# A change to a kernel

A Trainium2 kernel in raw Bass. Each change is traced through the code before it is run; then its result is given, and at the end why.

## The inputs

From the reference program:

~~~python
D_MODEL = 1024
BATCH = 1
SEQ = 512
DEPTH = 2
DEC_BATCH = 8
DEC_SEQ = 4
PAST_LEN = 2048
PAGE_SIZE = 128
N_GLA = (DEPTH + 1) // 2
N_MLA = DEPTH // 2
ALPHA = (2.0 * DEPTH) ** 0.25
BETA = (8.0 * DEPTH) ** -0.25
LN_EPS = 1e-5
RMS_EPS = 1e-6
NEG_INF = -1e30
GLA_HEADS = 4
GLA_DK = D_MODEL // 2 // GLA_HEADS
GLA_DV = D_MODEL // GLA_HEADS
GLA_GATE_RANK = 16
GLA_TAU = 16.0
GLA_CHUNK = 64
GLA_IN = 2 * GLA_HEADS * GLA_DK + 2 * GLA_HEADS * GLA_DV + GLA_GATE_RANK
MLA_HEADS = D_MODEL // 128
MLA_D_NOPE = 128
MLA_D_ROPE = 64
MLA_D_V = 128
MLA_Q_LORA = 3 * D_MODEL // 4
MLA_KV_LORA = D_MODEL // 4
MLA_IN = MLA_Q_LORA + MLA_KV_LORA + MLA_D_ROPE
ROPE_THETA = 10000.0
Q_BLOCK = 128
PEER_HEADS = 8
PEER_N_KEYS = 128
PEER_N_EXPERTS = PEER_N_KEYS ** 2
PEER_TOPK = 16
PEER_D_QUERY = 256
PEER_BLOCK = 128
kernel_name = 'hybrid_gla_mla_peer_step'
~~~

The reference program's inputs, by name, type and shape:

~~~text
x_prompt: float32 [1, 512, 1024]
x_sample: float32 [8, 4, 1024]
c_prompt: float32 [1, 1024]
c_sample: float32 [8, 1024]
cache_ckv: float32 [1, 160, 128, 256]
cache_krope: float32 [1, 160, 128, 64]
state_gla: float32 [1, 8, 4, 128, 256]
page_table: int32 [8, 16]
ada_w: float32 [2, 1024, 6144]
ada_b: float32 [2, 6144]
ln_g: float32 [2, 2, 1024]
ln_b: float32 [2, 2, 1024]
gla_w_in: float32 [1, 1024, 3088]
gla_w_g2: float32 [1, 16, 512]
gla_b_g: float32 [1, 512]
gla_norm_g: float32 [1, 256]
gla_w_o: float32 [1, 1024, 1024]
mla_w_in: float32 [1, 1024, 1088]
mla_g_q: float32 [1, 768]
mla_g_kv: float32 [1, 256]
mla_w_uq: float32 [1, 768, 1536]
mla_w_uk: float32 [1, 256, 8, 128]
mla_w_uv: float32 [1, 256, 8, 128]
mla_w_o: float32 [1, 1024, 1024]
peer_w_q: float32 [2, 1024, 2048]
peer_k1: float32 [2, 128, 128]
peer_k2: float32 [2, 128, 128]
peer_u: float32 [2, 16384, 1024]
peer_v: float32 [2, 16384, 1024]
~~~

## The kernel

This version passes the check below. Parts that the changes do not touch are left out, as marked.

~~~python
import numpy as np
import concourse.bass as bass
from concourse import mybir
from contextlib import ExitStack
F32 = mybir.dt.float32
F32R = mybir.dt.float32r
I32 = mybir.dt.int32
U32 = mybir.dt.uint32
ALU = mybir.AluOpType
ACT = mybir.ActivationFunctionType
AX = mybir.AxisListType.X
P = 128
D = 1024
KC = D // P
SEQ, DEC_B, DEC_T, PAST, PAGE = 512, 8, 4, 2048, 128
NS_TOK = DEC_B * DEC_T
N = SEQ + NS_TOK
HALF = N // 2
TILES = [(i, P) for i in range(SEQ // P)] + [(SEQ // P, NS_TOK)]
NT = len(TILES)
# ... lines 21 to 23 left out
GH, GDK, GDV, GCH, GTAU = 4, 128, 256, 64, 16.0
NCHUNK = SEQ // GCH
MH, QLORA, KVL, DR, DN = 8, 768, 256, 64, 128
QC = QLORA // P
MSCALE = float(DN + DR) ** -0.5
PH, NK, TOPK = 8, 128, 16
TROWS, TCOLS = 4, 4
TCAND = TROWS * TOPK + (TOPK - TROWS) * TCOLS
RING = 8
SLOT = 1024
TPG = 4
# ... lines 35 to 40 stand in the diff
                    ("causal", P), ("causal_s", DEC_T), ("row_start", TOPK)):
        out[name] = (at, n)
# ... lines 43 to 52 left out
    ps, js = p[:NS_TOK], j[:, :NS_TOK]
# ... lines 54 to 74 left out
        self.eng, self.sem, self.n = eng, sem, 0
# ... lines 76 to 83 left out
class Mark:
    def __init__(self, sem, base):
        self.sem, self.base = sem, base
    def __call__(self, n):
        return self.sem, n + self.base
class Ring:
    def __init__(self, buf, landed, used):
        self.buf, self.landed, self.used = buf, landed, used
        self.loaded = self.taken = 0
# ... lines 93 to 97 left out
        self.loaded = n + 1
    def load_loop(self, sp, srcs, first, count):
        base = self.loaded
# ... lines 101 to 106 left out
        self.loaded = base + (count - first) * RING
# ... lines 108 to 110 left out
        self.taken = n + 1
# ... lines 112 to 114 left out
        self.buf, self.width, self.at = buf, width, 0
# ... lines 116 to 129 left out
def cols(tile, np_):
    return slice(tile * P, tile * P + np_)
def build(nc, d):
    ctx = ExitStack()
    with ctx:
        sb = lambda name, w, dt=F32: ctx.enter_context(nc.sbuf_tensor(name, [P, w], dt))
        sem = lambda name: ctx.enter_context(nc.semaphore(name))
        shared = {}
        turns_taken = sem("turns_taken")
# ... lines 139 to 162 stand in the diff
        used = ring.used
        con_in, x_in, stage_over = sem("con_in"), sem("x_in"), sem("stage_over")
        dve_chain = Steps(nc.vector, sem("dve_step"))
        stages, plan = [], [0]
        def reserve(n):
            plan[0] += n
            return plan[0] - n
        def transpose(pe, out, in_):
            return pe.transpose(out, in_, ident[0:in_.shape[0], 0:in_.shape[0]])
# ... lines 172 to 204 left out
        def stage_ada():
# ... lines 206 to 214 left out
            def sp(e):
                e.dma_start(con[:, :], d["con"]).then_inc(con_in, 16)
                e.dma_start(cT, d["cT"]).then_inc(c_in, 16)
                for j in range(RING):
                    ring.load(e, d["ada_w"][j])
                for t, np_ in TILES:
                    e.dma_start(x[0:np_, t, :], d["x"][t * P:t * P + np_, :]).then_inc(x_in, 16)
                ring.load_loop(e, lambda i, j: d["ada_w"][i * RING + j], 1, G6)
            def pool(e):
                e.dma_start(bias[0:NSEQ], d["ada_b"].broadcast_to([NSEQ, G6 * D])).then_inc(bias_in, 16)
                e.wait_ge(row_done, G6 + 2)
                e.dma_start(d["mod"], rows[0:NSEQ]).then_inc(rows_saved, 16)
                e.wait_ge(rows_saved, 16)
            def act(e):
                e.wait_ge(c_in, 16)
                e.activation(condT, cT, ACT.Silu).then_inc(cond_ready, 1)
            def pe(e):
# ... lines 232 to 245 left out
                for l in range(2):
                    for w, q in enumerate((0, 1, 3, 4)):
                        for k in range(KC):
                            o = (w * KC + k) * NSEQ
                            src = (l * 6 + q) * D + k * P
                            mm = transpose(e, ps[:, 4 + l, o:o + NSEQ], rows[0:NSEQ, src:src + P])
                    mm.then_inc(colT_ps, 1)
            def dve(e):
                e.wait_ge(bias_in, 16)
                e.sem_inc(row_done, 2)
                with e.Fori(0, G6 // 2) as i:
                    for u in range(2):
                        e.wait_ge(used, i * 16 + 8 * (u + 1))
                        o = bass.ds((i * 2 + u) * D, D)
                        e.tensor_tensor(rows[0:NSEQ, o], ps[0:NSEQ, 2 * u:2 * u + 2, :].rearrange("p a b -> p (a b)"),
                                        bias[0:NSEQ, o], ALU.add).then_inc(row_done, 1)
                for l in range(2):
                    e.wait_ge(colT_ps, l + 1)
                    v = ps[:, 4 + l, 0:4 * KC * NSEQ].rearrange("p (w r) -> p w r", w=4)
                    o = modT[:, l].rearrange("p w k s -> p w (k s)")
# ... lines 266 to 271 stand in the diff
            xT_ps, hT_done, tmp_done = mark("xT_ps", KC + 1), mark("hT_done", KC), mark("hT_tmp", 2)
            shift, scale = modT[:, l, 2 * which], modT[:, l, 2 * which + 1]
            def sp(e):
                pass
            def pe(e):
                e.wait_ge(x_in, 16 * NT)
# ... lines 278 to 286 left out
            def act(e):
                for k in range(KC):
                    e.wait_ge(*xT_ps(k + 1))
                    e.activation(hT[:, k, 0:SEQ], ps[:, k % 4, :], ACT.Identity,
                                 bias=shift[:, k, 0:1], scale=scale[:, k, 0:1]).then_inc(hT_done.sem, 1)
            def dve(e):
                e.wait_ge(*xT_ps(KC + 1))
                v = ps[:, 4, 0:KC * NS_TOK].rearrange("p (k s t) -> p k s t", k=KC, t=DEC_T)
                spread = lambda m: m[:, :, 1:].unsqueeze(3).broadcast_to([P, KC, DEC_B, DEC_T])
                e.tensor_tensor(tmp, v, spread(scale), ALU.mult).then_inc(tmp_done.sem, 1)
                e.wait_ge(*tmp_done(1))
# ... lines 298 to 307 stand in the diff
            st, mv = A(NT, 2, 6), A(NT, 2)
            rstd, shift = A(NT), A(NT)
            rows_in, z_ready, var_ready, std_ready, coef_ready, x_std, x_gained = (mark(*s) for s in (
                ("gate_rows_in", 64), ("out_gated", 2 * NT), ("var_ready", NT), ("std_ready", NT), ("norm_coef", NT),
                ("x_standard", NT), ("x_gained", NT)))
            tps = mark("y_tok_ps", NT) if yT is not None else None
            out_rows = RowProduct(2, reserve(8)) if w_o is not None else None
            y0 = (l * 6 + (5 if which else 2)) * D
            def sp(e):
                if w_o is not None:
                    for s in range(8):
                        ring.load(e, d[w_o][s])
            def pool(e):
                e.wait_ge(*rows_in(64))
                for t, np_ in TILES:
                    e.wait_ge(*x_gained(t + 1))
                    e.tensor_tensor(x[0:np_, t], x[0:np_, t], lnb[0:np_], ALU.add)
            def pe(e):
                if w_o is not None:
                    for g in range(2):
# ... lines 328 to 330 left out
                        out_rows.group(e, hT, lambda t: (5 * g + t) % 8, bank_free)
                else:
# ... lines 333 to 340 stand in the diff
                e.dma_start(gate[0:NS_TOK, 1], d["mod"][1:NSEQ, y0:y0 + D].unsqueeze(1).broadcast_to(
                    [DEC_B, DEC_T, D])).then_inc(rows_in.sem, 16)
                r = 2 * l + which
                e.dma_start(lng, d["ln_g"][r:r + 1, :].broadcast_to([P, D])).then_inc(rows_in.sem, 16)
                e.dma_start(lnb, d["ln_b"][r:r + 1, :].broadcast_to([P, D])).then_inc(rows_in.sem, 16)
# ... lines 346 to 351 left out
            def dve(e):
                D_ = dve_chain
                gated = [0]
                def residual(t, np_, g):
                    if w_o is not None:
                        out_rows.wait(e, g, t)
                        b = (5 * g + t) % 8
                    else:
                        e.wait_ge(*tps(t + 1))
                        b = 2 * (t % 4) + g
                    i = gated[0]
                    gated[0] += 1
                    c = slice(g * 512, (g + 1) * 512)
                    e.tensor_tensor(z[0:np_, i % 2], ps[0:np_, b, :], gate[0:np_, t // 4, c], ALU.mult).then_inc(z_ready.sem, 1)
# ... lines 366 to 375 left out
                def coefficients(t, np_):
                    r, one = slice(0, np_), slice(t, t + 1)
                    e.wait_ge(*std_ready(t + 1))
                    D_(e.reciprocal(rstd[r, one], rstd[r, one]))
                    e.tensor_scalar(shift[r, one], mv[r, t, 0:1], rstd[r, one], -1.0, ALU.mult, ALU.mult).then_inc(coef_ready.sem, 1)
# ... lines 381 to 397 left out
        def stage_gla():
# ... lines 399 to 418 left out
            rstd = A(GH)
            last, last_s = A(GH, NCHUNK), A(GH, DEC_B)
            base = reserve(24)
# ... lines 422 to 433 stand in the diff
            gate_bank = lambda t: 4 + t % 4
            def sp(e):
                for s in range(24):
                    ring.load(e, d["gla_w"][s])
# ... lines 438 to 737 left out
        def stage_search(l):
# ... lines 739 to 754 left out
            ITEMS = [(g, t, np_) for g in range(4) for t, np_ in TILES]
# ... lines 756 to 761 left out
            def sp(e):
                for s in range(16):
                    ring.load(e, d["peer_wq"][l, s])
# ... lines 765 to 832 left out
            def dve(e):
# ... lines 834 to 850 left out
                def coefficients(n):
                    r, v = slice(0, ITEMS[n][2]), n % 2
                    e.wait_ge(*qstd(n + 1))
                    S_(e.reciprocal(rstd[r, v], rstd[r, v]))
                    e.scalar_tensor_tensor(out=shift[r, v], in0=mv[r, v, :, 0], scalar=-1.0, in1=rstd[r, v],
                                           op0=ALU.mult, op1=ALU.mult).then_inc(qcoef.sem, 1)
# ... lines 857 to 944 left out
                for t, np_ in TILES:
                    v = G[0:np_, t].rearrange("p (h k) -> p h k", h=PH)
                    e.tensor_tensor(gd[0:np_, t].rearrange("p (h k) -> p h k", h=PH), v, v[:, :, 0:1].broadcast_to([np_, PH, TOPK]),
                                    ALU.subtract).then_inc(diff_done.sem, 1)
                for t, np_ in TILES:
                    v = gd[0:np_, t].rearrange("p (h k) -> p h k", h=PH)
                    e.wait_ge(*gexp_done(t + 1))
                    S_(e.tensor_reduce(gs[0:np_, t], v, AX, ALU.add))
# ... lines 953 to 958 stand in the diff
            return sp, pe, act, dve, pool
# ... lines 960 to 970 left out
            return ins
# ... lines 972 to 977 stand in the diff
            cur_done, oh1_done, oh2_done, oh_read, g_out, gated_done = (mark(*s) for s in (
# ... lines 979 to 1013 left out
            def dve(e):
# ... lines 1015 to 1021 stand in the diff
                        e.wait_ge(*oh_read(g + 1))
                        if q % 2 == 0:
# ... lines 1024 to 1055 left out
                    e.dma_start(d["G"][bass.ds(i * 2 + u, 1)].rearrange("b p c -> (b p) c"), gb[:, u]).then_inc(stored[u].sem, 16)
# ... lines 1057 to 1060 left out
        def stage_experts(l):
            A = Arena(arena_buf, exp_w)
            Y = A(KC, N)
            gel = A(2, N)
            gt = A(NBLK, TPG * 32)
            turns = NK // TPG
            base = reserve(turns * RING)
            order = [("u", 0), ("u", 1), ("u", 2), ("u", 3), ("v", 0), ("v", 1), ("v", 2), ("v", 3)]
            assert len(order) == RING and TPG == 4
# ... lines 1070 to 1075 stand in the diff
            dve_parts = (order.index(("v", 1)), order.index(("v", 3)))
            def lo_part(e, i, o, j):
                e.wait_ge(*w_hi_done(i * RING + (o * RING + j + 1)))
                if j in dve_parts or (j - 1) % RING in dve_parts:
                    e.wait_ge(used, i * RING + (o * RING + base + j))
# ... lines 1081 to 1083 left out
                e.tensor_tensor(p[:, 1], ring_buf[:, (base + j) % RING, :], p[:, 0].bitcast(F32), ALU.subtract).then_inc(used, 1)
            def sp(e):
                def src(i, j):
                    kind, tt = order[j]
                    t = i * TPG + tt
# ... lines 1089 to 1095 stand in the diff
                    e.wait_ge(used, i * RING + (o * RING + base + order.index(("u", tt)) + 1))
                    e.wait_ge(*h_read(i * TPG + (o * TPG + tt + 1)))
# ... lines 1098 to 1105 left out
                def output(i, o):
# ... lines 1107 to 1134 left out
                def hi_part(i, o, j):
                    n = base + j
                    e.wait_ge(ring.landed[n % RING], i * 16 + 16 * (o + n // RING + 1))
                    e.activation(parts(*order[j])[:, 0], ring_buf[:, n % RING, :], ACT.Copy).then_inc(w_hi_done.sem, 1)
                def gelu(i, tt):
                    e.wait_ge(*h_ps(i * TPG + (tt + 1)))
                    e.wait_ge(*a_done(i * TPG + (tt + 1)))
                    e.activation(halves(gel[:, tt % 2]), pair(2 * (tt % 2)), ACT.Gelu).then_inc(h_read.sem, 1)
                def a_hi(i, tt):
                    e.wait_ge(*g_mul_done(i * TPG + (tt + 1)))
                    e.activation(aR[:, 0, tt], gel[:, tt % 2], ACT.Copy).then_inc(a_hi_done.sem, 1)
# ... lines 1146 to 1166 left out
                def gates(i, o):
                    src = d["G"].rearrange("b p c -> p b c")[:, :, bass.ds(i * (TPG * 32) + o * (TPG * 32), TPG * 32)]
                    e.dma_start(gt, src).then_inc(g_in.sem, 16)
# ... lines 1170 to 1183 left out
            def dve(e):
                def multiply(i, o, tt):
                    e.wait_ge(*h_read(i * TPG + (o * TPG + tt + 3)))
                    v = lambda a: a.rearrange("p (b n) -> p b n", n=32)
                    g = v(gel[:, tt % 2])
                    e.tensor_tensor(g, g, gt[:, :, tt * 32:(tt + 1) * 32], ALU.mult).then_inc(g_mul_done.sem, 1)
# ... lines 1190 to 1199 stand in the diff
                    multiply(i, o, 1)
                def second_half(i, o):
# ... lines 1202 to 1205 left out
                    for tt in (2, 3):
                        multiply(i, o, tt)
# ... lines 1208 to 1224 stand in the diff
            ckvT, krT = A(2, N), A(N)
# ... lines 1226 to 1239 left out
            ss, var, rstd = A(NT, 3), A(NT, 2), A(NT, 2)
            krr = A(NT, DR)
# ... lines 1242 to 1248 stand in the diff
                    src = d["mla_win"][s]
                    ring.load(e, src if s < 8 else src[:, 0:KC * DR])
# ... lines 1251 to 1285 left out
            def act(e):
                for g in range(2):
                    for t, np_ in TILES:
# ... lines 1289 to 1292 left out
                        if g == 0:
                            e.activation(junk[0:np_], ps[0:np_, b, :], ACT.Square, accum_out=ss[0:np_, t, 0:1]).then_inc(ss_done, 1)
                        else:
                            for w in range(2):
# ... lines 1297 to 1304 stand in the diff
                    e.activation(cqT[:, :, cols(t, np_)], v[:, 0:QC, 0:np_], ACT.Copy)
                    e.activation(ckvT[:, :, cols(t, np_)], v[:, QC:QC + 2, 0:np_], ACT.Copy)
                    e.activation(krT[0:DR, cols(t, np_)], ps[0:DR, 7, 0:np_], ACT.Copy).then_inc(cT_done, 1)
            def dve(e):
# ... lines 1309 to 1311 left out
                for g in range(2):
                    for t, np_ in TILES:
# ... lines 1314 to 1317 left out
                        else:
                            S_(e.tensor_copy(cq[0:np_, t, 512:768], ps[0:np_, b, 0:256]))
                            e.tensor_copy(ckv[0:np_, t], ps[0:np_, b, 256:512]).then_inc(raw_done, 1)
                            S_(e.tensor_tensor(ss[0:np_, t, 0:1], ss[0:np_, t, 0:1], ss[0:np_, t, 1:2], ALU.add))
# ... lines 1322 to 1332 stand in the diff
                    S_(e.scalar_tensor_tensor(out=cq[r, t], in0=cq[r, t], scalar=rstd[r, t, 0:1], in1=gq[r], op0=ALU.mult, op1=ALU.mult))
# ... lines 1334 to 1518 left out
            table_in, new_in = sem("page_table_in"), sem("new_latents_in")
# ... lines 1520 to 1526 stand in the diff
                    for u in (1, 2):
                        front(i, u)
                        back(i, u - 1)
                last = DEC_B // 2 - 1
# ... lines 1531 to 1549 left out
            def pe3(e):
# ... lines 1551 to 1586 left out
                e.wait_ge(s_pT, DEC_B + 1)
# ... lines 1588 to 1594 stand in the diff
                    for v in range(2):
# ... lines 1596 to 1599 left out
                        e.activation(pr[0:32, v, PAST:PAST + DEC_T], sm[0:32, v, 0, 0:DEC_T], ACT.Exp, bias=sm[0:32, v, 1, 0:1], scale=MSCALE,
                                     accum_out=sm[0:32, v, 3, 0:1]).then_inc(s_exp, 1)
            def dve3(e):
# ... lines 1603 to 1657 left out
                v = ps[:, 5, :].rearrange("p (c b h t) -> p c h b t", c=2, b=DEC_B, h=MH)
# ... lines 1659 to 1672 stand in the diff
            stages.append(stage_gates(l))
            stages.append(stage_experts(l))
            stages.append(stage_close(l, 1, yT=Arena(arena_buf, arena_w)(KC, N)))
        peer(0)
# ... lines 1677 to 1683 stand in the diff
                e.dma_start(d["o_y"][t * P:t * P + np_], x[0:np_, t]).then_inc(y_out, 16)
            e.wait_ge(y_out, 16 * NT)
# ... lines 1686 to 1695 left out
        def _(sp):
# ... lines 1697 to 1761 left out
    for name, shape in outs.items():
        d[name] = nc.dram_tensor(name, shape, F32, kind="ExternalOutput").ap()
    d["mod"] = nc.dram_tensor("mod_rows", (NSEQ, 12 * D), F32, kind="Internal").ap()
    d["G"] = nc.dram_tensor("gates_dense", (NBLK, P, NK * 32), F32, kind="Internal").ap()
# ... lines 1766 to 1779 left out
~~~

## The check

Each version is built for the chip and then run in the instruction-level simulator with its race detector on. The run must end, and the outputs must be finite and agree with the reference within bounds. A version can fail by a data race, a semaphore race, a deadlock, NaN or inf, wrong values, a read of memory that it has not written, or a refusal by the build. The simulator fills memory that was never written with NaN and refuses most reads of bytes that still belong to an earlier tile.

## Change 1, to the kernel above

~~~diff
--- before.py
+++ after.py
@@ -35,6 +35,11 @@
 NBLK = N // 32
 OHB = 8
 NPAGE = PAST // PAGE
+PICK = 3
+DENSE = [(0, 0, 3 * P), (3 * P, SEQ, NS_TOK)]
+ND = 3 * P + NS_TOK
+DBLK = ND // 32
+STREAM = 32
 def const_layout():
     at, out = 0, {}
     for name, n in (("ident", P), ("iota", P), ("chunk", P), ("chunk_s", NS_TOK), ("seqsel", DEC_B),
@@ -139,24 +144,35 @@
         def alone(e):
             e.sem_inc(turns_taken, 1)
         def mark(name, per_use):
-            handle, uses = shared.get(name, (None, 0))
+            handle, base = shared.get(name, (None, 0))
             handle = handle or sem(name)
-            shared[name] = (handle, uses + 1)
-            return Mark(handle, uses * per_use)
+            shared[name] = (handle, base + per_use)
+            return Mark(handle, base)
         ring_buf = sb("ring", RING * SLOT)[:, :].rearrange("p (s c) -> p s c", c=SLOT)
         x = sb("x", NT * D)[:, :].rearrange("p (t c) -> p t c", c=D)
-        hT = sb("hT", KC * N)[:, :].rearrange("p (k n) -> p k n", n=N)
+        hT_buf = sb("hT", KC * N)
+        hT = hT_buf[:, :].rearrange("p (k n) -> p k n", n=N)
         modT = sb("modT", 2 * 4 * KC * NSEQ)[:, :].rearrange("p (l w k s) -> p l w k s", l=2, w=4, s=NSEQ)
         lay, ncon = const_layout()
         con = sb("con", ncon)
-        arena_w, exp_w = 34200, 7700
+        arena_w, exp_w, pick_exp_w = 34392, 7700, 11000
         with ExitStack() as over:
             over.enter_context(nc.sbuf_tensor("scratch_head", [P, exp_w], F32))
             r_sb = lambda name, *shape: over.enter_context(nc.sbuf_tensor(name, [P, *shape], F32R))
             hR, aR = r_sb("h_parts", 2, KC, N)[:], r_sb("a_parts", 2, TPG, N)[:]
             uR, vR = r_sb("u_parts", 2, 2, D)[:], r_sb("v_parts", TPG, 2, D)[:]
+        with ExitStack() as over:
+            over.enter_context(nc.sbuf_tensor("scratch_head_d", [P, pick_exp_w], F32))
+            r_sb = lambda name, *shape: over.enter_context(nc.sbuf_tensor(name, [P, *shape], F32R))
+            hD, aD = r_sb("h_parts_d", 2, KC, ND)[:], r_sb("a_parts_d", 2, TPG, ND)[:]
+            uD, vD = r_sb("u_parts_d", 2, 2, D)[:], r_sb("v_parts_d", TPG, 2, D)[:]
         arena_buf = sb("arena", arena_w)
         ps = ctx.enter_context(nc.psum_tensor("ps", [P, 8, 512], F32))
+        pick_u, pick_v = (arena_buf[:, arena_w - w * P:arena_w - (w - 1) * P].bitcast(I32) for w in (3, 2))
+        pick_gate = arena_buf[:, arena_w - P:arena_w]
+        u_rows = nc.dram_tensor("u_rows", (NK * NK, D), F32, kind="Internal").ap()
+        v_rows = d["peer_v"].rearrange("l a (b c) -> (l a b) c", c=D)
+        u_stored = [sem("u_stored0"), sem("u_stored1")]
         K = {name: con[:, a:a + n] for name, (a, n) in lay.items()}
         ident = K["ident"]
         ring = Ring(ring_buf, [sem(f"slot{i}_landed") for i in range(RING)], sem("slots_used"))
@@ -266,6 +282,7 @@
                     e.tensor_copy(o[:, 0:4:2], v[:, 0:4:2]).then_inc(colT_done, 1)
                     e.tensor_scalar(o[:, 1:4:2], v[:, 1:4:2], 1.0, None, ALU.add).then_inc(colT_done, 1)
             return sp, pe, act, dve, pool
+        PICKED = (1,)
         def stage_modulate(l, which):
             A = Arena(arena_buf, arena_w)
             tmp = A(KC, DEC_B, DEC_T)
@@ -298,10 +315,10 @@
                 o = hT[:, :, SEQ:N].rearrange("p k (s t) -> p k s t", t=DEC_T)
                 e.tensor_tensor(o, tmp, spread(shift), ALU.add).then_inc(tmp_done.sem, 1)
             return sp, pe, act, dve, lambda e: None
-        def stage_close(l, which, w_o=None, yT=None):
+        def stage_close(l, which, w_o=None, yT=None, picked=False):
             A = Arena(arena_buf, arena_w)
             if yT is not None:
-                A.at = KC * N
+                A.at = KC * (ND if picked else N)
             gate = A(2, D)
             lng, lnb = A(D), A(D)
             z = A(2, 512)
@@ -333,8 +350,12 @@
                     for t, np_ in TILES:
                         if t == 4:
                             e.wait_ge(*z_ready(2))
+                        if picked and t == PICK:
+                            e.sem_inc(tps.sem, 1)
+                            continue
+                        c = slice(DENSE[1][0], ND) if picked and t > PICK else cols(t, np_)
                         for k in range(KC):
-                            mm = transpose(e, ps[0:np_, 2 * (t % 4) + k // 4, (k % 4) * P:(k % 4 + 1) * P], yT[:, k, cols(t, np_)])
+                            mm = transpose(e, ps[0:np_, 2 * (t % 4) + k // 4, (k % 4) * P:(k % 4 + 1) * P], yT[:, k, c])
                         mm.then_inc(tps.sem, 1)
             def act(e):
                 e.dma_start(gate[:, 0], d["mod"][0:1, y0:y0 + D].broadcast_to([P, D])).then_inc(rows_in.sem, 16)
@@ -422,12 +443,14 @@
             vr = RowProduct(4, base + 8)
             small_in = sem("gla_small_in")
             qk_done, gl_ps, gl_done = sem("qk_done"), sem("gl_ps"), sem("gl_done")
-            g_ps, lsp_done, g_done = sem("g_ps"), sem("lsp_done"), sem("g_done")
-            B_ps, B_done, D_done, exp_done, kd_done = sem("B_ps"), sem("B_done"), sem("D_done"), sem("exp_done"), sem("kd_done")
-            vr_done, ket_ps, ket_done = sem("vr_done"), sem("ket_ps"), sem("ket_done")
-            att_ps, att_done, ds_ps, ds_done = sem("att_ps"), sem("att_done"), sem("ds_ps"), sem("ds_done")
-            o_ps, o_read, ovar, ostd, on_done, oT_ps, oT_done = (sem(s) for s in (
-                "o_ps", "o_read", "o_var", "o_std", "on_done", "oT_ps", "oT_done"))
+            first = lambda name, n: mark(name, n).sem
+            g_ps, lsp_done, g_done = first("g_ps__dot_done", NT), first("lsp_done__coef_ready", NT), first("g_done__acc_done", NT)
+            B_ps, B_done, D_done, exp_done, kd_done = first("B_ps__dots_gelu", NT), sem("B_done"), sem("D_done"), sem("exp_done"), sem("kd_done")
+            vr_done, ket_ps, ket_done = sem("vr_done"), first("ket_ps__v_hi", NT), first("ket_done__u_lo", NT)
+            att_ps, att_done, ds_ps, ds_done = first("att_ps__v_lo", NT), first("att_done__u_turned", NT), sem("ds_ps"), sem("ds_done")
+            o_ps = sem("o_ps")
+            o_read, ovar, ostd, on_done, oT_ps, oT_done = (first(s, NT) for s in (
+                "o_read__xrow_done", "o_var__rms_var", "o_std__rms_std", "on_done__smp_uv_ps", "oT_ps__smp_uv", "oT_done__xrow_ps"))
             S0_in, qsel_done, kem_done, s_out = [sem("S0_in0"), sem("S0_in1")], sem("qsel_done"), sem("kem_done"), [sem("S_out0"), sem("S_out1")]
             sp_out, state_zero = sem("gla_state_out"), sem("att_zero")
             bank_vr = lambda g, t: (5 * g + t) % 8
@@ -953,6 +976,11 @@
                     S_(e.reciprocal(gs[0:np_, t], gs[0:np_, t]))
                     e.tensor_tensor(G[0:np_, t].rearrange("p (h k) -> p h k", h=PH), v, gs[0:np_, t].unsqueeze(2).broadcast_to([np_, PH, TOPK]),
                                     ALU.mult).then_inc(gates_done.sem, 1)
+                if l in PICKED:
+                    e.scalar_tensor_tensor(out=pick_u, in0=E1[:, PICK], scalar=float(NK), in1=E2[:, PICK], op0=ALU.mult, op1=ALU.add)
+                    S_(e.tensor_scalar(gd[:, 0], E1[:, PICK], float(l * NK), float(NK), ALU.add, ALU.mult))
+                    e.tensor_tensor(pick_v, gd[:, 0], E2[:, PICK], ALU.add)
+                    e.tensor_copy(pick_gate, G[:, PICK])
                 e.wait_ge(*slot_ps(1))
                 e.tensor_copy(slotT[:, :, 0:SEQ], ps[:, 0:3, :]).then_inc(slot_done.sem, 1)
                 e.tensor_copy(slotT[:, :, SEQ:N], ps[:, 3, 0:3 * NS_TOK].rearrange("p (w n) -> p w n", w=3)).then_inc(slot_done.sem, 1)
@@ -972,6 +1000,7 @@
         def stage_gates(l):
             A = Arena(arena_buf, arena_w)
             slotT = A(3, N)
+            NBLK = DBLK if l in PICKED else N // 32
             cur = A(2, 3, 32)
             oh1, oh2 = A(OHB, 4, NK), A(OHB, 4, NK)
             gb = A(2, NK * 32)
@@ -1015,7 +1044,7 @@
                 e.wait_ge(*oh_read(OHB))
                 def body(i, u):
                     b = i * 2 + u
-                    e.tensor_copy(cur[:, u], slotT[:, :, bass.ds(b * 32, 32)]).then_inc(cur_done.sem, 1)
+                    e.tensor_copy(cur[:, u], slotT[:, :, SEQ:N] if isinstance(i, int) else slotT[:, :, bass.ds(b * 32, 32)]).then_inc(cur_done.sem, 1)
                     e.wait_ge(*cur_done(b + 1))
                     for q in range(8):
                         g = i * 16 + (8 * u + q)
@@ -1070,6 +1099,12 @@
             g_in, h_ps, h_read, a_hi_done, a_done, y_ps, y_read, y_zero = (mark(*s) for s in (
                 ("G_in", 16 * turns), ("H_ps", TPG * turns), ("H_read", TPG * turns + 2), ("A_hi", TPG * turns), ("A_done", TPG * turns + 2),
                 ("Y_ps", KC * turns + 1), ("Y_read", KC * turns + 2), ("Y_zero", 1)))
+            flat = hT_buf[:, :]
+            turn_in = [flat[:, D * v:D * (v + 1)] for v in range(2)]
+            turn_out = [flat[:, D * (v + 2):D * (v + 3)] for v in range(2)]
+            turn_landed = [sem("u_turn_in0"), sem("u_turn_in1")]
+            rows_of = lambda n: u_rows[bass.ds(n * NK, NK)].rearrange("(b c) f -> c b f", c=STREAM)
+            u_turned = mark("att_done__u_turned", NK + 2)
             w_hi_done, g_mul_done, h_split = mark("W_hi", RING * turns), mark("G_multiplied", TPG * turns), mark("h_split", 2)
             def parts(kind, j):
                 return (uR if kind == "u" else vR)[:, j % 2 if kind == "u" else j]
@@ -1089,7 +1124,30 @@
                     if kind == "u":
                         return d["peer_uT"][l, bass.ds(t, 1)].rearrange("a p c -> (a p) c")
                     return d["peer_v"][l][:, bass.ds(t * D, D)]
-                ring.load_loop(e, src, 0, turns)
+                def store_rows(n, v):
+                    for q in range(4):
+                        e.dma_start(rows_of(n)[:, :, 2 * P * q:2 * P * (q + 1)],
+                                    turn_out[v][STREAM * q:STREAM * (q + 1)].rearrange("p (b f) -> p b f", b=4)).then_inc(u_stored[v], 16)
+                def turn(i, first=False):
+                    for j in range(RING):
+                        n = base + j
+                        e.wait_ge(used, i * RING + (n - RING + 1))
+                        e.dma_start(ring_buf[:, n % RING, :], src(i, j)).then_inc(ring.landed[n % RING], 16)
+                        if j % 2:
+                            q = j // 2
+                            e.wait_ge(*u_turned(i * TPG + (q + 1)))
+                            e.dma_start(turn_in[q % 2], d["peer_uT"][l + 1, bass.ds(i * TPG + q, 1)].rearrange("a p c -> (a p) c")
+                                        ).then_inc(turn_landed[q % 2], 16)
+                            if not (first and q < 2):
+                                store_rows(i * TPG + (q - 2), q % 2)
+                e.wait_ge(*h_split(2))
+                turn(0, first=True)
+                with e.Fori(1, turns) as i:
+                    turn(i)
+                ring.loaded = base + turns * RING
+                for n in (NK - 2, NK - 1):
+                    e.wait_ge(*u_turned(n + 3))
+                    store_rows(n, n % 2)
             def pe(e):
                 def hidden(i, o, tt):
                     hi, lo = parts("u", tt)[:, 0], parts("u", tt)[:, 1]
@@ -1190,10 +1248,19 @@
                 def a_lo(i, o, tt):
                     e.wait_ge(*a_hi_done(i * TPG + (o * TPG + tt + 1)))
                     e.tensor_tensor(aR[:, 1, tt], gel[:, tt % 2], aR[:, 0, tt].bitcast(F32), ALU.subtract).then_inc(a_done.sem, 1)
+                def turn_u(i, o, q):
+                    v = q % 2
+                    e.wait_ge(turn_landed[v], i * 32 + (32 * o + 16 * (q // 2 + 1)))
+                    e.wait_ge(u_stored[v], i * 128 + (128 * o + 64 * (q // 2 + 1)))
+                    alone(e)
+                    e.transpose(turn_out[v].rearrange("p (b k r) -> p k b r", b=4, k=KC),
+                                turn_in[v].rearrange("p (k b r) -> p k b r", b=4, k=KC)).then_inc(u_turned.sem, 1)
                 def add_y(i):
                     for m in range(KC):
                         e.wait_ge(*y_ps(i * KC + (m + 2)))
                         e.tensor_tensor(halves(Y[:, m]), halves(Y[:, m]), pair(4 + 2 * (m % 2)), ALU.add).then_inc(y_read.sem, 1)
+                        if m % 2 and not isinstance(i, int):
+                            turn_u(i, 1, m // 2)
                 def first_half(i, o):
                     e.wait_ge(*g_in(i * 16 + (o * 16 + 16)))
                     multiply(i, o, 0)
@@ -1208,17 +1275,276 @@
                         a_lo(i, o, tt)
                 e.sem_inc(y_read.sem, 2)
                 e.sem_inc(a_done.sem, 2)
+                e.sem_inc(u_turned.sem, 2)
+                for v in range(2):
+                    e.sem_inc(u_stored[v], 64)
                 e.wait_ge(*h_split(1))
                 e.tensor_tensor(hR[:, 1], hT, hR[:, 0].bitcast(F32), ALU.subtract).then_inc(h_split.sem, 1)
                 e.memset(Y.rearrange("p k n -> p (k n)"), 0.0).then_inc(y_zero.sem, 1)
                 e.wait_ge(*y_zero(1))
                 first_half(0, 0)
+                turn_u(0, 0, 0)
+                turn_u(0, 0, 1)
                 second_half(0, 0)
+                turn_u(0, 0, 2)
+                turn_u(0, 0, 3)
                 with e.Fori(0, turns - 1) as i:
                     first_half(i, 1)
                     add_y(i)
                     second_half(i, 1)
                 add_y(turns - 1)
+                for v in range(2):
+                    e.wait_ge(u_stored[v], 64 * (NK // 2 + 1))
+            return sp, pe, act, dve, pool
+        def stage_experts_picked(l):
+            A = Arena(arena_buf, pick_exp_w)
+            Y = A(KC, ND)
+            gel = A(2, ND)
+            gt = A(DBLK, TPG * 32)
+            xrow = A(D)
+            v_got = A(TPG, D)
+            dots, coef = A(TPG), A(TPG)
+            u_got = hT_buf[:, 0:TPG * D].rearrange("p (s c) -> p s c", c=D)
+            hR, aR, uR, vR = hD, aD, uD, vD
+            ACC = 6
+            acc = ps[:, ACC:ACC + 2, :].rearrange("p b n -> p (b n)")
+            turns = NK // TPG
+            base = reserve(turns * RING)
+            n_slots = TPG * turns
+            g_in, h_ps, h_read, a_hi_done, a_done, y_ps, y_read = (mark(*s) for s in (
+                ("gate_rows_in", 16 * turns), ("H_ps", n_slots), ("H_read", n_slots + TPG), ("A_hi", n_slots), ("A_done", n_slots + 2),
+                ("Y_ps", KC * turns + 1), ("Y_read", KC * turns + 2)))
+            u_hi, v_hi, u_lo, v_lo, g_mul = (mark(s, n_slots) for s in ("W_hi", "ket_ps__v_hi", "ket_done__u_lo", "att_ps__v_lo", "G_multiplied"))
+            h_split, zeroed, xrow_ps, xrow_done = mark("h_split", 4), mark("Y_zero", 2), mark("oT_done__xrow_ps", 1), mark("o_read__xrow_done", 1)
+            dot_done, coef_ready, acc_done, gelu_done = (mark(*s) for s in (
+                ("g_ps__dot_done", n_slots), ("lsp_done__coef_ready", turns), ("g_done__acc_done", n_slots), ("B_ps__dots_gelu", turns)))
+            u_here, v_here = ([sem(f"{k}_row{j}_{l}") for j in range(TPG)] for k in "uv")
+            def sp(e):
+                def turn(i, first=False):
+                    for j in range(RING):
+                        n, tt = base + j, j % TPG
+                        if first:
+                            e.wait_ge(used, n - RING + 1)
+                        else:
+                            e.wait_ge(*(u_lo if j < TPG else v_lo)(i * TPG + (tt + 1 - TPG)))
+                        t = i * TPG + tt
+                        src = d["peer_uT"][l, bass.ds(t, 1)].rearrange("a p c -> (a p) c") if j < TPG else d["peer_v"][l][:, bass.ds(t * D, D)]
+                        e.dma_start(ring_buf[:, n % RING, :], src).then_inc(ring.landed[n % RING], 16)
+                turn(0, first=True)
+                with e.Fori(1, turns) as i:
+                    turn(i)
+                ring.loaded = base + turns * RING
+            def pe(e):
+                def hidden(t, tt):
+                    hi, lo = uR[:, tt % 2, 0], uR[:, tt % 2, 1]
+                    e.wait_ge(*u_lo(t * TPG + (tt + 1)))
+                    e.wait_ge(*h_read(t * TPG + (tt + 1)))
+                    for k in range(KC):
+                        m = slice(k * P, (k + 1) * P)
+                        for n, (w, v) in enumerate(((hi, 0), (hi, 1), (lo, 0))):
+                            mm = e.matmul(ps[:, tt, 0:ND], w[:, m], hR[:, v, k], start=(k == 0 and n == 0), stop=(k == KC - 1 and n == 2))
+                    mm.then_inc(h_ps.sem, 1)
+                def output(t):
+                    e.wait_ge(*v_lo(t * TPG + TPG))
+                    e.wait_ge(*a_done(t * TPG + (TPG + 2)))
+                    for m in range(KC):
+                        e.wait_ge(*y_read(t * KC + (m + 1)))
+                        rows = slice(m * P, (m + 1) * P)
+                        for tt in range(TPG):
+                            hi, lo = vR[:, tt, 0], vR[:, tt, 1]
+                            for n, (w, v) in enumerate(((hi, 0), (hi, 1), (lo, 0))):
+                                mm = e.matmul(ps[:, 4 + m % 2, 0:ND], w[:, rows], aR[:, v, tt],
+                                              start=(tt == 0 and n == 0), stop=(tt == TPG - 1 and n == 2))
+                        mm.then_inc(y_ps.sem, 1)
+                e.sem_inc(y_ps.sem, 1)
+                for k in range(KC):
+                    mm = transpose(e, ps[:, 4 + k // 4, (k % 4) * P:(k % 4 + 1) * P], hT[:, k, cols(PICK, P)])
+                mm.then_inc(xrow_ps.sem, 1)
+                e.wait_ge(*h_split(4))
+                for tt in range(TPG):
+                    hidden(0, tt)
+                e.wait_ge(*xrow_done(1))
+                with e.Fori(0, turns - 1) as i:
+                    hidden(i + 1, 0)
+                    hidden(i + 1, 1)
+                    output(i)
+                    hidden(i + 1, 2)
+                    hidden(i + 1, 3)
+                output(turns - 1)
+                ring.taken += turns * RING
+            def act(e):
+                def hi_part(t, j):
+                    n, tt = base + j, j % TPG
+                    e.wait_ge(ring.landed[n % RING], t * 16 + 16 * (n // RING + 1))
+                    if j < TPG:
+                        e.activation(uR[:, tt % 2, 0], ring_buf[:, n % RING, :], ACT.Copy).then_inc(u_hi.sem, 1)
+                    else:
+                        e.activation(vR[:, tt, 0], ring_buf[:, n % RING, :], ACT.Copy).then_inc(v_hi.sem, 1)
+                def gelu(t, tt):
+                    e.wait_ge(*h_ps(t * TPG + (tt + 1)))
+                    e.wait_ge(*a_done(t * TPG + (tt + 1)))
+                    e.activation(gel[:, tt % 2], ps[:, tt, 0:ND], ACT.Gelu).then_inc(h_read.sem, 1)
+                def a_hi(t, tt):
+                    e.wait_ge(*g_mul(t * TPG + (tt + 1)))
+                    e.activation(aR[:, 0, tt], gel[:, tt % 2], ACT.Copy).then_inc(a_hi_done.sem, 1)
+                def gates(t):
+                    src = d["G"][0:DBLK].rearrange("b p c -> p b c")[:, :, bass.ds(t * (TPG * 32), TPG * 32)]
+                    e.dma_start(gt, src).then_inc(g_in.sem, 16)
+                def picked_gelu(c):
+                    e.wait_ge(*dot_done(c * TPG + TPG))
+                    e.activation(dots, dots, ACT.Gelu).then_inc(gelu_done.sem, 1)
+                def turn(t, first=False, last=False):
+                    gelu(t, 0)
+                    hi_part(t, 2)
+                    gelu(t, 1)
+                    hi_part(t, 3)
+                    e.wait_ge(*y_ps(t * KC + 1))
+                    for j in range(TPG, RING):
+                        hi_part(t, j)
+                    if not first:
+                        picked_gelu(t - 1)
+                    if not last:
+                        e.wait_ge(*h_ps(t * TPG + 3))
+                        hi_part(t + 1, 0)
+                    a_hi(t, 0)
+                    a_hi(t, 1)
+                    gelu(t, 2)
+                    a_hi(t, 2)
+                    if not last:
+                        e.wait_ge(*h_ps(t * TPG + 4))
+                        hi_part(t + 1, 1)
+                    gelu(t, 3)
+                    a_hi(t, 3)
+                    if not last:
+                        gates(t + 1)
+                e.sem_inc(h_read.sem, TPG)
+                gates(0)
+                for at, start, n in DENSE:
+                    e.activation(hR[:, 0, :, at:at + n], hT[:, :, start:start + n], ACT.Copy).then_inc(h_split.sem, 1)
+                hi_part(0, 0)
+                hi_part(0, 1)
+                turn(0, first=True)
+                with e.Fori(1, turns - 1) as t:
+                    turn(t)
+                turn(turns - 1, last=True)
+                picked_gelu(turns - 1)
+            def pool(e):
+                def fetch(rows, at, to, here, s):
+                    e.indirect_dma_start(to, None, rows, bass.IndirectOffsetOnAxis(at[:, s:s + 1].bitcast(U32), 0)).then_inc(here, 16)
+                def u_fetch(c):
+                    for j in range(TPG):
+                        if c:
+                            e.wait_ge(*dot_done((c - 1) * TPG + j + 1))
+                        fetch(u_rows, pick_u, u_got[:, j], u_here[j], c * TPG + j)
+                def v_fetch(c):
+                    for j in range(TPG):
+                        if c:
+                            e.wait_ge(*acc_done((c - 1) * TPG + j + 1))
+                        fetch(v_rows, pick_v, v_got[:, j], v_here[j], c * TPG + j)
+                def v_parts(t):
+                    for tt in range(TPG):
+                        e.wait_ge(*v_hi(t * TPG + tt + 1))
+                        e.tensor_tensor(vR[:, tt, 1], ring_buf[:, (base + TPG + tt) % RING, :], vR[:, tt, 0].bitcast(F32), ALU.subtract).then_inc(v_lo.sem, 1)
+                for v in range(2):
+                    e.wait_ge(u_stored[v], 64 * (NK // 2 + 1))
+                e.wait_ge(*h_split(4))
+                e.wait_ge(*xrow_ps(1))
+                for t in range(turns):
+                    if t:
+                        v_fetch(t - 1)
+                    u_fetch(t)
+                    v_parts(t)
+                v_fetch(turns - 1)
+            def dve(e):
+                def u_part(t, tt):
+                    e.wait_ge(*u_hi(t * TPG + (tt + 1)))
+                    e.tensor_tensor(uR[:, tt % 2, 1], ring_buf[:, (base + tt) % RING, :], uR[:, tt % 2, 0].bitcast(F32), ALU.subtract).then_inc(u_lo.sem, 1)
+                def multiply(t, tt):
+                    e.wait_ge(*h_read(t * TPG + (tt + 1 + TPG)))
+                    v = lambda a: a.rearrange("p (b n) -> p b n", n=32)
+                    g = v(gel[:, tt % 2])
+                    e.tensor_tensor(g, g, gt[:, :, tt * 32:(tt + 1) * 32], ALU.mult).then_inc(g_mul.sem, 1)
+                def a_lo(t, tt):
+                    e.wait_ge(*a_hi_done(t * TPG + (tt + 1)))
+                    e.tensor_tensor(aR[:, 1, tt], gel[:, tt % 2], aR[:, 0, tt].bitcast(F32), ALU.subtract).then_inc(a_done.sem, 1)
+                def dot(c, j):
+                    e.wait_ge(u_here[j], c * 16 + 16)
+                    if j == 0 and not (isinstance(c, int) and c == 0):
+                        e.wait_ge(*coef_ready(c))
+                    e.scalar_tensor_tensor(out=u_got[:, j], in0=u_got[:, j], scalar=1.0, in1=xrow, op0=ALU.mult, op1=ALU.mult,
+                                           accum_out=dots[:, j:j + 1]).then_inc(dot_done.sem, 1)
+                def coefficients(c):
+                    e.wait_ge(*gelu_done(c + 1))
+                    g = pick_gate[:, c * TPG:(c + 1) * TPG] if isinstance(c, int) else pick_gate[:, bass.ds(c * TPG, TPG)]
+                    e.tensor_tensor(coef, dots, g, ALU.mult).then_inc(coef_ready.sem, 1)
+                def accumulate(c, j):
+                    e.wait_ge(v_here[j], c * 16 + 16)
+                    if j == 0:
+                        e.wait_ge(*coef_ready(c + 1))
+                    if not (isinstance(c, int) and c == 0 and j == 0):
+                        e.wait_ge(*acc_done(c * TPG + j))
+                    e.scalar_tensor_tensor(out=acc, in0=v_got[:, j], scalar=coef[:, j:j + 1], in1=acc, op0=ALU.mult, op1=ALU.add
+                                           ).then_inc(acc_done.sem, 1)
+                def add_y(t, first=False):
+                    if not first:
+                        coefficients(t - 1)
+                    for m in range(KC):
+                        e.wait_ge(*y_ps(t * KC + (m + 2)))
+                        e.tensor_tensor(Y[:, m], Y[:, m], ps[:, 4 + m % 2, 0:ND], ALU.add).then_inc(y_read.sem, 1)
+                        if m < TPG:
+                            if not first:
+                                accumulate(t - 1, m)
+                        else:
+                            dot(t, m - TPG)
+                def first_half(t):
+                    e.wait_ge(*g_in(t * 16 + 16))
+                    multiply(t, 0)
+                    u_part(t, 2)
+                    multiply(t, 1)
+                    u_part(t, 3)
+                def second_half(t, last=False):
+                    if not last:
+                        u_part(t + 1, 0)
+                    a_lo(t, 0)
+                    a_lo(t, 1)
+                    multiply(t, 2)
+                    a_lo(t, 2)
+                    if not last:
+                        u_part(t + 1, 1)
+                    multiply(t, 3)
+                    a_lo(t, 3)
+                e.sem_inc(y_read.sem, 2)
+                e.sem_inc(a_done.sem, 2)
+                e.wait_ge(*h_split(2))
+                for at, start, w in DENSE:
+                    e.tensor_tensor(hR[:, 1, :, at:at + w], hT[:, :, start:start + w], hR[:, 0, :, at:at + w].bitcast(F32), ALU.subtract).then_inc(h_split.sem, 1)
+                u_part(0, 0)
+                u_part(0, 1)
+                e.memset(Y.rearrange("p k n -> p (k n)"), 0.0).then_inc(zeroed.sem, 1)
+                e.memset(acc, 0.0).then_inc(zeroed.sem, 1)
+                e.wait_ge(*xrow_ps(1))
+                e.tensor_copy(xrow.rearrange("p (a k r) -> p k a r", a=4, k=KC),
+                              ps[:, 4:6, :].rearrange("p b (k a r) -> p (b k) a r", a=4, r=STREAM)).then_inc(xrow_done.sem, 1)
+                e.wait_ge(*zeroed(2))
+                e.wait_ge(*xrow_done(1))
+                first_half(0)
+                second_half(0)
+                first_half(1)
+                add_y(0, first=True)
+                second_half(1)
+                with e.Fori(1, turns - 2) as t:
+                    first_half(t + 1)
+                    add_y(t)
+                    second_half(t + 1)
+                first_half(turns - 1)
+                add_y(turns - 2)
+                second_half(turns - 1, last=True)
+                add_y(turns - 1)
+                coefficients(turns - 1)
+                for j in range(TPG):
+                    accumulate(turns - 1, j)
+                e.wait_ge(*v_lo(n_slots))
+                e.sem_inc(used, turns * RING)
             return sp, pe, act, dve, pool
         def stage_latent():
             A = Arena(arena_buf, arena_w)
@@ -1242,7 +1568,7 @@
             base = reserve(9)
             lat_rows = RowProduct(2, base)
             rows_in, ss_done, raw_done = sem("mla_rows_in"), sem("sumsq_done"), sem("raw_done")
-            rvar, rstd_done, norm_done, lat_out = sem("rms_var"), sem("rms_std"), sem("latents_done"), sem("latents_out")
+            rvar, rstd_done, norm_done, lat_out = mark("o_var__rms_var", 1), mark("o_std__rms_std", 1), sem("latents_done"), sem("latents_out")
             cT_ps, cT_done = sem("latT_ps"), sem("latT_done")
             def sp(e):
                 for s in range(9):
@@ -1297,8 +1623,8 @@
                                 e.wait_ge(ss_done, 5 + 2 * t + w)
                                 e.activation(junk[0:np_, 0:256], ps[0:np_, b, w * 256:(w + 1) * 256], ACT.Square,
                                              accum_out=ss[0:np_, t, 1 + w:2 + w]).then_inc(ss_done, 1)
-                e.wait_ge(rvar, 1)
-                e.activation(rstd, var, ACT.Sqrt).then_inc(rstd_done, 1)
+                e.wait_ge(*rvar(1))
+                e.activation(rstd, var, ACT.Sqrt).then_inc(rstd_done.sem, 1)
                 for t, np_ in TILES:
                     e.wait_ge(cT_ps, t + 1)
                     v = ps[:, 5:7, :].rearrange("p b (k n) -> p (b k) n", k=4)
@@ -1322,11 +1648,11 @@
                             e.tensor_scalar(var[0:np_, t, 0:1], ss[0:np_, t, 0:1], 1.0 / QLORA, RMS_EPS, ALU.mult, ALU.add)
                             S_(e.tensor_scalar(var[0:np_, t, 1:2], ss[0:np_, t, 2:3], 1.0 / KVL, RMS_EPS, ALU.mult, ALU.add))
                 e.wait_ge(raw_done, 10)
-                e.sem_inc(rvar, 1)
+                e.sem_inc(rvar.sem, 1)
                 e.wait_ge(used, base + 9)
                 for t, np_ in TILES:
                     S_(e.tensor_copy(kr[0:np_, t], ps[0:np_, t, 0:DR]))
-                e.wait_ge(rstd_done, 1)
+                e.wait_ge(*rstd_done(1))
                 S_(e.reciprocal(rstd, rstd))
                 for t, np_ in TILES:
                     r = slice(0, np_)
@@ -1520,7 +1846,7 @@
             keys_of, vals_of = [sem(f"page_keys_in{u}") for u in range(2)], [sem(f"page_values_in{u}") for u in range(2)]
             cur_done, s_ps, s_nmax, s_exp, s_prob, s_pT_ps, s_pT, s_ol, s_ol_done = (sem("smp_" + s) for s in (
                 "cur", "scores", "nmax", "exp", "prob", "pT_ps", "pT", "olat_ps", "olat"))
-            u_ps, u_done = sem("smp_uv_ps"), sem("smp_uv")
+            u_ps, u_done = mark("on_done__smp_uv_ps", 1), mark("oT_ps__smp_uv", 1)
             def sweep(e, front, back):
                 front(0, 0)
                 with e.Fori(0, DEC_B // 2 - 1) as i:
@@ -1588,7 +1914,7 @@
                 for h in range(MH):
                     for c in range(2):
                         mm = e.matmul(ps[:, 0, h * 32:(h + 1) * 32], wuv[:, c, h], olS[:, c, h], start=(c == 0), stop=(c == 1))
-                mm.then_inc(u_ps, 1)
+                mm.then_inc(u_ps.sem, 1)
             def act3(e):
                 e.sem_inc(s_exp, 1)
                 with e.Fori(0, DEC_B // 2) as i:
@@ -1659,14 +1985,20 @@
                 for c in range(2):
                     ins = e.tensor_copy(olS[:, c].rearrange("p h (b t) -> p h b t", t=DEC_T), v[:, c])
                 ins.then_inc(s_pT, 1)
-                e.wait_ge(u_ps, 1)
-                e.tensor_copy(hT[:, :, SEQ:N], ps[:, 0, 0:MH * 32].rearrange("p (h n) -> p h n", h=MH)).then_inc(u_done, 1)
+                e.wait_ge(*u_ps(1))
+                e.tensor_copy(hT[:, :, SEQ:N], ps[:, 0, 0:MH * 32].rearrange("p (h n) -> p h n", h=MH)).then_inc(u_done.sem, 1)
             page_stage = [len(stages)]
             stages.append((sp3, pe3, act3, dve3, pool3))
         stages.append(stage_ada())
         stages.append(stage_modulate(0, 0))
         stages.append(stage_gla())
         stages.append(stage_close(0, 0, w_o="gla_wo"))
+        def peer_dense_and_picked(l):
+            stages.append(stage_modulate(l, 1))
+            stages.append(stage_search(l))
+            stages.append(stage_gates(l))
+            stages.append(stage_experts_picked(l))
+            stages.append(stage_close(l, 1, yT=Arena(arena_buf, arena_w)(KC, ND), picked=True))
         def peer(l):
             stages.append(stage_modulate(l, 1))
             stages.append(stage_search(l))
@@ -1677,7 +2009,7 @@
         stages.append(stage_modulate(1, 0))
         stage_latent()
         stages.append(stage_close(1, 0, w_o="mla_wo"))
-        peer(1)
+        peer_dense_and_picked(1)
         y_out = sem("y_out")
         def store(e):
             for t, np_ in TILES:
~~~

### Trace

1. Hunks in order.
 - Constants: PICK=3, DENSE, ND=416, DBLK=13, STREAM=32.
 - `mark`: a running base replaces uses*per_use.
 - Buffers: `hT_buf`, arena 34392, a second overlay hD/aD/uD/vD, `pick_u`, `pick_v`, `pick_gate` in the last 384 arena columns, DRAM `u_rows`, the view `v_rows`, `u_stored`.
 - `stage_close`: a picked branch; tile 3 is not transposed; Y is ND wide.
 - `stage_gla`, latent and the sample stage: semaphores become shared marks.
 - `stage_search`: writes the picks.
 - `stage_gates`: 13 blocks.
 - `stage_experts`: 128 extra loads, DVE transposes and stores into `u_rows`.
 - `stage_experts_picked`: new; dense for 416 tokens, indirect row fetches for tile 3, accumulation in PSUM banks 6 and 7.
 - Driver: the second peer call is replaced.

2. Space. Per partition in words: hD 2*8*416=6656, aD 3328, uD 4096, vD 8192, together 22272; with the 11000 head this is 33272. The picks begin at 34392-384=34008, so they survive. Inside the head: Y 3328, gel 832, gt 1664, xrow 1024, v_got 4096, dots and coef 8, which is 10952 of 11000. `hT_buf` is 8*544=4352, and both `u_got` and the four turning buffers need 4096. This closes. Whether the search arena stays below 34008 lies in left-out lines.

3. Marks. "H_read" gets 130 in the first experts stage and 128+4 in the second; the second base is 130, and `gelu` for t=0 waits a_done 1 past its base, given by `e.sem_inc(a_done.sem, 2)`. "h_split" has 2, then base 2 with two ACT and two DVE increments, matching `h_split(4)`. "gate_rows_in" takes 64 per close and 16*32 in the picked stage. The NT counts for GLA's marks rest on left-out lines.

4. Turning pipeline in `stage_experts(0)`. `u_turned` starts at 2. SP at q=0 waits 1 and loads turn_in[0]; at q=2 it waits 3, which is transpose 0 done, then reloads turn_in[0] and stores rows 0. DVE at q=2 waits `u_stored[0]` for 128 = 64 seeded + 4*16 of store 0. In loop trip i=0, `turn_u(0,1,0)` asks for landed 32*1+16=48, the third load of that buffer, and stored 192, i.e. stores 0 and 2. At the end, n=126 and 127 wait u_turned 129 and 130 = NK+2, and 64*65 is awaited. `hT` is overwritten only after `e.wait_ge(*h_split(2))`, after both readers of hT. No cycle and no early overwrite.

5. Does the transposed row agree with `xrow` column by column? `turn_in` column is k*128+b*32+r, with partition 32a+f. A VectorE transpose works in 32x32 blocks, as the Trainium skill's VectorE page states, so turn_out[32a+r, b*256+k*32+f] holds expert column b*32+r, feature k*128+32a+f. `store_rows` puts partition group a at columns 256a. `xrow` is written through "p (a k r) -> p k a r", giving column 256a+32k+r. The feature orders agree.

6. Which row does each expert land in? `rows_of(n)` is `u_rows[bass.ds(n * NK, NK)]` with "(b c) f -> c b f", so expert column e = b*32+r of tile n is stored at row n*128+e. Thus u row = 128*tile + column.

7. Which row does the same expert have in `v_rows`? The dense load is `d["peer_v"][l][:, bass.ds(t * D, D)]`: partition a, block t. `hidden` puts u column e on PSUM partition e; `output` contracts vR partition e with aR partition e for the same tt, and tt comes from the same t. So the expert (tile t, column e) pairs with v partition a=e, block b=t. The view "l a (b c) -> (l a b) c" gives it row l*16384 + 128*e + t. Thus v row = 128*column + tile: the two tables are stored in opposite orders.

8. Do the indices reflect that? `pick_u` is `in0=E1[:, PICK], scalar=float(NK), in1=E2[:, PICK]`, i.e. 128*E1+E2. `pick_v` is (E1 + l*128)*128 + E2, i.e. l*16384+128*E1+E2. The v index selects column E1 and tile E2. The u index selects tile E1 and column E2. Example E1=5, E2=9: v fetches row 16384+649, column 5 of tile 9; u fetches row 649, which step 6 filled with column 9 of tile 5. These are different experts unless E1=E2.

9. Can another line undo this? `fetch(u_rows, pick_u, ...)` and `fetch(v_rows, pick_v, ...)` use the indices unchanged on axis 0. The peer_uT source in `turn` uses `i * TPG + q`, and `store_rows` is called with the same number two later with the matching buffer, so no permutation intervenes. If E1 and E2 had the other meaning, v would be the wrong one instead; one of the two is wrong either way. Both indices stay below 16384 and 32768, so nothing is out of bounds and the values are finite.

10. Remaining places. `dot` multiplies u_got by xrow, both written before. `acc` occupies banks 6 and 7, while `hidden` uses 0 to 3 and output 4 and 5; `accumulate` has one PSUM input. u_got overwrites hT only after `h_split(4)` and `xrow_ps(1)`. The close stage reads tile 3 at banks 2*3+g = 6, 7, where acc lies. In gates, blocks 0 to 11 cover 384 tokens and the integer trip takes SEQ:N.

11. In `stage_close`, `e.sem_inc(tps.sem, 1)` follows the transposes of tiles 0 to 2 on PE without a wait. Could it count before tile 2's transpose ends? The Trainium skill's PSUM page warns that a sequencer-only increment is no completion signal. Whether `sem_inc` is of that class here is not settled by the printed lines, so this remains a possible semaphore race.

12. Weighing. The swapped u index is certain on every schedule: nearly all of tile 3's 16*8 picked dots use another expert's u row, changing 128 tokens of `o_y` by the whole peer activation. The sem_inc of step 11 is only possible. Forecast: the run ends with finite outputs that differ from the reference.

Verdict before the run: it gives wrong values (chance of passing: 6 in 100).

### Result

The version failed with a semaphore race.

~~~text
SemaphoreRace: DVE (I-13984) waits for semaphore $207 y_tok_ps >= 6, which can be met by PE (I-6576) (incremented it to 6) and also by PE (I-6593) (incremented it to 9): on hardware the wait may pass after either.
~~~

## Trying a fix

Step 11 found this race. The base of `y_tok_ps` is 5, so the wait for 6 needs tile 0's transposes; the bare `sem_inc`, counted as 9, does not wait for them. Steps 6 to 8 also hold: `pick_u` has the wrong index order, and the patch swaps it.

~~~diff
--- before.py
+++ after.py
@@ -352,4 +352,5 @@
                             e.wait_ge(*z_ready(2))
                         if picked and t == PICK:
+                            e.wait_ge(*tps(PICK))
                             e.sem_inc(tps.sem, 1)
                             continue
@@ -978,5 +979,5 @@
                                     ALU.mult).then_inc(gates_done.sem, 1)
                 if l in PICKED:
-                    e.scalar_tensor_tensor(out=pick_u, in0=E1[:, PICK], scalar=float(NK), in1=E2[:, PICK], op0=ALU.mult, op1=ALU.add)
+                    e.scalar_tensor_tensor(out=pick_u, in0=E2[:, PICK], scalar=float(NK), in1=E1[:, PICK], op0=ALU.mult, op1=ALU.add)
                     S_(e.tensor_scalar(gd[:, 0], E1[:, PICK], float(l * NK), float(NK), ALU.add, ALU.mult))
                     e.tensor_tensor(pick_v, gd[:, 0], E2[:, PICK], ALU.add)
~~~

PE now waits for 8, so the increment to 9 follows the three transposes counted by the waits for 6, 7 and 8. That wait needs only PE's own earlier work, so it adds no cycle, and the totals stay. The swapped `pick_u` gives row 128*tile+column, provided E1 is the first key index, which likely matches the natural order of `peer_v`. Another hidden race or a value error in the new stage remains possible. Chance of passing: 77 in 100.

The patched version passed the check.

The run confirms that both hunks together end cleanly with values in bounds; neither hunk was tested alone, and the patched version was not run on a chip. The wait cures the race. That `E1` is the first key index was a guess, since the lines that would settle it are left out.

## Why change 1 failed

By the Trainium skill's PSUM page, the sequencer waits only for earlier instructions to be dispatched, so its own increment is no completion signal. Before the change, tile 3's count came from its last transpose. On a chip, DVE could read banks 0 and 1 while PE still writes them (not run). Second rule: an index must follow the order in which its table was stored.

The trace in hindsight. Step 11 reached the fault but closed it as "not settled by the printed lines". The PSUM page it cited lists semaphore operations among the sequencer-only instructions.

Step 12 then ranked it below the swapped index as "only possible", and its forecast that the run ends with wrong values was false. The race detector objects to the missing order itself, while wrong values are seen only when outputs are compared after the run ends.

The second fault, steps 6 to 9, holds by the printed code. The first run did not show it. The patched version does not have it: its u index now follows the order in which `u_rows` is stored. The old index's failure in the check was not seen.

To carry over. When a bare semaphore increment replaces one that an engine instruction made on completion, check every wait that does not count it. It is safe if it is ordered after that wait, or after the increments that the wait counted. If it is ordered after neither and can stand in for one of them, that is a race even where no wrong output has been seen.
